# A change to a kernel

A Trainium2 kernel in raw Bass. Each change is traced through the code before it is run; then its result is given, and at the end why.

## The inputs

From the reference program:

~~~python
D_MODEL = 1024
BATCH = 1
SEQ = 512
DEPTH = 1
CTX_LEN = 256
GRID_W = 64
D_MIX = D_MODEL
D_ATTN = D_MIX // 2
D_CONV = D_MIX - D_ATTN
HEAD_DIM = 64
N_Q_HEADS = D_ATTN // HEAD_DIM
N_KV_HEADS = 2
GROUP = N_Q_HEADS // N_KV_HEADS
ROPE_AXIS_DIM = HEAD_DIM // 2
ROPE_THETA = 10000.0
Q_BLOCK = 128
CONV_WIDTH = 31
CONV_PAD = (CONV_WIDTH - 1) // 2
EPS = 1e-6
Q_LO, Q_HI = 0, D_ATTN
K_LO, K_HI = Q_HI, Q_HI + N_KV_HEADS * HEAD_DIM
V_LO, V_HI = K_HI, K_HI + N_KV_HEADS * HEAD_DIM
ZA_LO, ZA_HI = V_HI, V_HI + D_ATTN
GLU_LO, GLU_HI = ZA_HI, ZA_HI + 2 * D_CONV
ZC_LO, ZC_HI = GLU_HI, GLU_HI + D_CONV
D_IN = ZC_HI
N_MIXERS = 2
MIX_WIDTH = 3 * D_MODEL // 4
MEM_WIDTH = D_MODEL - MIX_WIDTH
MEM_HEADS = 4
MEM_HEAD_DIM = MEM_WIDTH // MEM_HEADS
MEM_TOKENS = 256
RWKV_HEADS = MIX_WIDTH // HEAD_DIM
DECAY_LORA = 64
ICLR_LORA = 64
GATE_LORA = 128
RWKV_COLS = 3 * MIX_WIDTH + DECAY_LORA + ICLR_LORA + GATE_LORA
RWKV_IN = RWKV_COLS + MEM_WIDTH
D_FF = 4 * D_MODEL
def setup_inputs(seed=0):
    out = dict(first_inputs(seed))
    for name, value in second_inputs(seed + 1).items():
        if name != "x":
            out[name + "_2"] = value
    return out
def setup_inputs(seed=0):
    import zlib
    import numpy as np
    out = dict(_drawn_inputs(seed))
    spreads = {}
    factors = {'ctx': 3.117,
     'b_mod': 2.964,
     'q_norm_w': 8.0,
     'k_norm_w': 8.0,
     'conv_b': 7.034,
     'conv_ln_w': 3.613,
     'conv_ln_b': 8.0,
     'b_pw': 5.864,
     'mem_norm_g_2': 8.0,
     'mem_q_norm_g_2': 8.0,
     'mem_k_norm_g_2': 8.0,
     'rw_w2_2': 4.837,
     'rw_a0_2': 3.578,
     'rw_k_k_2': 11.239,
     'rw_lnx_g_2': 11.696,
     'rw_lnx_b_2': 55.264,
     'norm_ffn_g_2': 3.637,
     'rw_r_k_2': 3.107}
    for name, (base, spread) in spreads.items():
        noise = np.random.default_rng([zlib.crc32(name.encode()), seed]).standard_normal(out[name].shape)
        drawn = base * np.exp(spread * noise) if base else spread * noise
        out[name] = jnp.asarray(drawn.astype(out[name].dtype))
    for name, factor in factors.items():
        out[name] = (out[name] * factor).astype(out[name].dtype)
    return out
~~~

## The kernel

This version passes the check below. Parts that the changes do not touch are left out, as marked.

~~~python
from contextlib import ExitStack
import numpy as np
import concourse.bass as bass
from concourse import mybir
F32 = mybir.dt.float32
F32R = mybir.dt.float32r
ALU = mybir.AluOpType
ACT = mybir.ActivationFunctionType
AX = mybir.AxisListType.X
P = 128
D = 1024
DK = D // P
S = 512
SC = 256
SM = 256
DH = 64
NQ = 4
# ... lines 18 to 23 left out
NP = 6
C = 64
NC = S // C
G = 4
PARITIES = 2
HEADS = 2
# ... lines 30 to 38 left out
KK_LEAST = 1e-24
KK_SCALE = 2.0 ** 16
# ... lines 41 to 81 left out
TAT = {}
# ... lines 83 to 88 left out
EARLY_BEFORE = {"a0": 0, "g0": 1, "a1": 2, "g1": 3}
IN_BLOCKS = ([f"{x}{i}" for i in range(CK) for x in "ag"] + ["k", "v"] + [f"q{j}" for j in range(NQ)]
             + [f"zc{i}" for i in range(CK)] + [f"za{j}" for j in range(NQ)])
BLOCKS = ([n for k in range(DK)
           for n in [f"shift{k}", f"scale{k}"] + [x for x in EARLY if EARLY_BEFORE[x] == k]]
# ... lines 94 to 113 left out
OWN_BUFFERS = 6
# ... lines 115 to 120 left out
    return f"{x}_{p + 2}" if p + 2 < NP else {"k": "qm0", "r": "qm1"}[x]
def beside_level(p, b):
    last = {LEVELS[0]: ["gm"], LEVELS[1]: ["gv"], LEVELS[3]: ["gg"]}.get(b, []) if p else []
    following = {LEVELS[1]: ["v"], LEVELS[3]: ["bon"]}.get(b, []) if p + 1 < NP else []
    return [f"{x}_{p - 1}" for x in last] + [f"{x}_{p + 1}" for x in following]
QZ_BLOCKS = [f"q{j}" for j in range(NQ)] + [f"zc{i}" for i in range(CK)] + [f"za{j}" for j in range(NQ)]
CTX_TILE = 5
# ... lines 128 to 133 stand in the diff
        if k < DK:
            o.append((f"m{k}", 1, 4 + k % 2))
    def modulated_turn(k):
        if k < DK:
            o.append((f"mt{k}", 1, 6 + k % 2))
    for k in range(2):
        modulated(k)
        modulated_turn(k)
    for k in range(DK):
        for late in range(2):
            o.extend((x, 1, EARLY.index(x)) for x in early_parts(k)[late] if EARLY_BEFORE[x] == k)
            if not late:
                modulated(k + 2)
        modulated_turn(k + 2)
        if k == DK - 2:
            o.append(("ctx_sum", 1, 6))
# ... lines 150 to 156 stand in the diff
        if n == 0:
            add("v_hi")
        elif n <= NQ:
            add(f"hs{1 + n}", f"rot{n}")
    for u in range(STEPS + VALUE_LAG):
        if u < STEPS:
            for h in range(2):
                o.append((f"s{u}_{h}", 2, 2 * h))
        t, v = u - TURN_LAG, u - VALUE_LAG
        for h in range(2):
            if 0 <= t < STEPS:
                for x in range(2):
                    o.append((f"pt{t}_{h}_{x}", 1, 4 + x))
            if h == 0 and v >= 0 and v % QT == 0:
                o.append((f"o{v // QT}", 1, 6))
        if u == STEPS + VALUE_LAG - 1:
            o.append((f"spread{NQ - 1}", 1, 2))
        if u in BESIDE_ATTENTION and BESIDE_ATTENTION[u][1] == 0:
            o.append((BESIDE_ATTENTION[u][0], 1, 7))
    add(*(f"out{m}" for m in range(5)), "mem_sum", *(f"out{m}" for m in range(5, DK)))
    add("kmem0", "h1_sum", "kmem1", "wdad", "hs6", "gd", "hs7")
# ... lines 178 to 185 stand in the diff
            aside(f"e{i}")
        if 0 <= i - MAHEAD < MUNITS:
            aside(f"et{i - MAHEAD}")
        v = i - MAHEAD - 1
        if v >= 0 and v % 8 == 0:
            o.append((f"mo{v // 8}", 1, 7))
    add(*(f"{x}_0" for x in "kwAr"), "vmem", "v_0", "kks_0", "bon_0", *(f"{x}_1" for x in "wAkr"), "kks_1")
    for p in range(NP):
        final = p == NP - 1
        if final:
            side_banks[0] = (4, 5, 6)
            side[0] = 0
        o.extend([(f"nf_{p}", 2, 0), (f"na_{p}", 2, 2), (f"ka_{p}", 2, 6)])
        o.extend((f"{x}_{p}", 1, n) for n, x in zip((0, 1, 4, 5), ("ta", "tb", "tk", "tv")))
        for n, b in enumerate(LEVELS):
            first = n % 2 * 2
            o.extend((f"y{b}_{p}_{h}", 1, first + h) for h in range(HEADS))
# ... lines 203 to 209 left out
            if b != LEVELS[-1]:
                o.extend((f"x{b}_{p}_{h}", 2, (first + 2 * h + 2) % 4) for h in range(HEADS))
            else:
                o.extend((f"xf_{p}_{h}", 1, 2 + h) for h in range(HEADS))
            if final:
                memory_unit(2 * n + 1)
        o.extend((f"wu_{p}_{h}", 1, h) for h in range(HEADS))
        if not final:
            aside(beside_chain(p, "k"))
        o.append((f"gr_{p}", 2, 2))
        o.append((f"f_{p}", 2, 0))
        o.append((f"yu_{p}", 2, 4 if final else 6))
        if final:
            side_banks[0] = (6, 3)
        for n in CHAIN:
# ... lines 225 to 227 left out
            o.append((f"h_{p}_{n}", 1, n % 2))
            if n == CHAIN[0]:
                o.append((f"yh_{p}", 1, 2))
            if n == G and p == NP - 2:
                o.append(("hs8", 1, 3))
        if p + 2 < NP:
            aside(f"kks_{p + 2}")
        elif not final:
            aside("hs9")
    for n, x in enumerate(("gm", "gv", "gg")):
        memory_unit(MU_CHAIN + len(CHAIN) + n)
        o.append((f"{x}_{NP - 1}", 1, n % 2))
    memory_unit(MU_CHAIN + len(CHAIN) + 3)
    rotation[0] = None
    add(*(f"mix{m}" for m in range(DK)))
    for h in range(HALVES):
        add(*(n for m in range(h * FH_TILES, (h + 1) * FH_TILES) for n in [f"up{m}"] + ["h2_sum"] * (m == 0)), *(f"down{h}_{m}" for m in range(DK)))
    return o
def tiles(name):
# ... lines 247 to 252 stand in the diff
        return 4
    return 2 if kind.startswith("o") and kind[1:].isdigit() else 1
def psum_plan():
# ... lines 256 to 261 stand in the diff
        for b in range(here, here + n):
            if last[b] is not None and last[b] not in before:
                before.append(last[b])
            last[b] = name
        assert name not in plan, name
        plan[name] = (here, n, fulls[here], frees[here], before)
        at = here + n
    return plan
def last_product(block):
    if block.startswith("gate"):
        return "gate_m" if int(block[4:]) >= DK - 2 else None
    if block.startswith("shift") or block.startswith("scale"):
# ... lines 274 to 276 left out
def build(nc, small, tables, xT, ctxT, memT, weights, saved, outT):
    plan = psum_plan()
    with ExitStack() as ctx:
# ... lines 280 to 295 left out
        CAT = sb("mixed", P, DK, S)
        TB = sb("tables_sb", P, NTAB)
# ... lines 298 to 302 left out
        HS = sb("head_squares", P, 2, S)
        HR = sb("head_rstd", P, 2, S)
# ... lines 305 to 307 left out
        T1, T2 = T12[:, 0, :], T12[:, 1, :]
# ... lines 309 to 313 left out
        psum = ctx.enter_context(nc.psum_tensor("psum", [P, 8 * S], F32))
# ... lines 315 to 323 left out
        SQ = region(0, DK, S)
        CV = region(4 * S, CK, S)
        CTX = region(12 * S, DK, SC)
        PT = region(8 * S, TURNED, SKEYS)
        at = 16 * S
# ... lines 329 to 342 left out
        CTS = [region(at, S), region(14456 - S, S)]; at += S
        MODROW = T1
        CTXSQ = region(16 * S, DK, SC)
        at = 0
# ... lines 347 to 351 left out
        K0, R0, V0, LG, EL, BV0 = (region(at + i * S, S) for i in range(6)); at += 6 * S
# ... lines 353 to 355 left out
        BV = [BV0, TB[:, TAT["cos"][0]:TAT["cos"][0] + S]]
        half = at
        TM, TAM, WU = (region(half + i * 2 * S, G, HEADS, 2 * C) for i in range(3))
        at = half + 6 * S
# ... lines 360 to 379 left out
        CATL = over("mixed_low", "work", half, P, DK, S)
# ... lines 381 to 383 left out
        MEMW = CAT[:].rearrange("p a b -> p (a b)").rearrange("p (a b) -> p a b", a=len(MEMORY_BLOCKS))
        WH = [over("in_weights_high", "work", 0, P, 2, D)]
        WL = [over("in_weights_low", "work", DK * S, P, 2, D)]
        WH.append(over("out_weights_high", "work", 0, P, 2, D))
        WL.append(over("out_weights_low", "work", 16 * S, P, 2, D))
        WH.append(over("pair_weights_high", "ring", 2 * D, P, 2, D))
        WL.append(over("pair_weights_low", "ring", 4 * D, P, 2, D))
        WH.append(over("weights_high", "work", 2 * FH_TILES * S, P, 2, D))
        WL.append(over("weights_low", "work", 2 * FH_TILES * S + 2 * D, P, 2, D))
# ... lines 393 to 400 left out
        assert half + DK * S <= 2 * FH_TILES * S and 2 * FH_TILES * S + 4 * D <= WORKW
        ROOMS = [region(20600 + i * D, D) for i in range(2)] + [region(4 * S + i * D, D) for i in range(2)]
        ROOMS += [region(14456, D), KVM[:]] + [x[:].rearrange("p a b -> p (a b)") for x in (HS, HR, SG)]
        def room_of(b):
            return ring[:, SLOT[b], :] if SLOT[b] < RING else ROOMS[SLOT[b] - RING]
        def col(name, i=0, rows=slice(0, P)):
            return SV[rows, AT[name] + i:AT[name] + i + 1]
        def cols(name, i, n):
            return SV[:, AT[name] + i:AT[name] + i + n]
        def tab(name):
            return TB[:, TAT[name][0]:TAT[name][0] + TAT[name][1]]
        def mask(name, *times):
            m = tab(name)
            for _ in times:
                m = m[:, None]
# ... lines 416 to 421 stand in the diff
            return bank(name).rearrange("p (h k c t) -> p h k c t", h=HEADS, k=2, c=G)
        def by_parity(name):
            return bank(name).rearrange("p (q n) -> p q n", q=PARITIES)
        NEG = SMALLT[:, 0:12]
        KA1 = SMALLT[:, 12:18]
        MU1 = SMALLT[:, 18:38]
        SILU_C = SILU[:].rearrange("p (k w) -> p k w", k=DK)
        QN8, MQN8 = SMALLT[:, 38:39], SMALLT[:, 39:40]
        SILU_E = SMALLT[:, 54:70]
        NEGMAX, ROWSUM, ROWINV = (SMALLT[:, 72 + 4 * i:76 + 4 * i] for i in range(3))
# ... lines 432 to 477 left out
        def bank(name, w=None, rows=slice(0, P)):
            b, n = plan[name][:2]
            return psum[rows, b * S:b * S + (w or n * S)]
# ... lines 481 to 501 left out
        def full_inc(ins, name):
            ins.then_inc(full[plan[name][0]], 1)
        def free_inc(ins, name):
            ins.then_inc(free[plan[name][0]], 1)
# ... lines 506 to 515 left out
        heads = ([("kx", (k_ready, 1)), ("kc", is_free("kc"))] + [(f"q{j}", (q_ready, j + 1)) for j in range(NQ)]
# ... lines 517 to 564 left out
        def _(pool):
# ... lines 566 to 570 left out
            for p in range(NP):
# ... lines 572 to 576 left out
                pool.tensor_tensor(KD[p % 2], k3, l3, ALU.mult).then_inc(kd_ready, 1)
        @block.tensor
        def _(pe):
            order = iter(psum_order())
            def take(name, w=None, rows=slice(0, P)):
                assert next(order)[0] == name, name
                for before in plan[name][4]:
                    pe.wait_ge(*is_free(before))
                return bank(name, w, rows)
# ... lines 586 to 589 left out
            def sum_over(name, src, n, w, each=None):
                out = take(name, w)
                for k in range(n):
                    if each:
                        pe.wait_ge(each[0], each[1] + k)
                    last = pe.matmul(out, tab("ones"), src(k), start=k == 0, stop=k == n - 1)
                full_inc(last, name)
            def project(block_name, name, src, w=S, each=None):
                wt = loaded(block_name)
                out = take(name, w)
                for k in range(DK):
                    if each:
                        pe.wait_ge(each[0], each[1] + k)
                    last = pe.matmul(out, wt[:, k * P:(k + 1) * P], src(k), start=k == 0, stop=k == DK - 1)
                full_inc(last, name)
            def split_product(block_name, out, high, low, order=range(DK), first=True, last=True, each=None):
# ... lines 606 to 608 left out
                for n, k in enumerate(order):
                    if each:
                        each(n, k)
                    wh, wl = (w[:, k * P:(k + 1) * P] for w in wsplit(q))
                    pe.matmul(out, wh, high(k), start=first and n == 0, stop=False)
                    pe.matmul(out, wh, low(k), start=False, stop=False)
                    ins = pe.matmul(out, wl, high(k), start=False, stop=last and n == len(order) - 1)
                return ins
            def in_product(block_name, name, each=None):
                full_inc(split_product(block_name, take(name), lambda k: UH[:, k, :], lambda k: UL[:, k, :],
# ... lines 619 to 627 stand in the diff
            def modulation(g, lo, hi):
                if lo == 0:
                    outs[g] = take(f"{g}_m")
                for k in range(lo, hi):
                    wt = loaded(f"{g}{k}")
                    for half in range(2):
                        group_at = (2 * half + k % 2) * GROUP_COLS
                        ins = pe.matmul(outs[g][group_at:group_at + GROUP_COLS, :], SILU_C[:, k, :],
                                        wt[:, half * S:(half + 1) * S], start=k < 2, stop=k >= DK - 2)
                        if k >= DK - 2:
                            full_inc(ins, f"{g}_m")
                    if k < DK - 2:
                        ins.then_inc(mod_block_used, 1)
            def modulation_turn(g, rows):
                pe.wait_ge(*is_free(f"{g}_m"))
                out = take(f"{g}_t", 2 * DK)
                for k in range(DK // 2):
                    last = pe.matmul(out[:, 4 * k:4 * k + 4], rows[:, k * P:(k + 1) * P], tab("pick"), start=True, stop=True)
                full_inc(last, f"{g}_t")
            outs = {}
            def modulated(k):
                if k >= DK:
                    return
                out = take(f"m{k}", P)
                wts = [loaded(f"{g}{k}") for g in ("shift", "scale")]
                for kk in range(DK):
                    for half, wt in enumerate(wts):
                        group_at = (2 * half + kk % 2) * GROUP_COLS
                        ins = pe.matmul(out[group_at:group_at + GROUP_COLS, :], SILU_C[:, kk, :],
                                        wt[:, kk * P:(kk + 1) * P], start=kk < 2, stop=kk >= DK - 2)
                        if kk >= DK - 2:
                            full_inc(ins, f"m{k}")
            def modulated_turn(k):
# ... lines 661 to 663 left out
                one(f"mt{k}", MODROW[:, k % 2 * P:(k % 2 + 1) * P], tab("pick"), 4)
            def early_products(k, names):
                for x in names:
                    first = EARLY_BEFORE[x]
                    if first == k:
                        outs[x] = take(x)
                    ins = split_product(x, outs[x], lambda k: UH[:, k, :], lambda k: UL[:, k, :],
                                        order=range(0 if first == k else k, k + 1), first=first == k,
# ... lines 672 to 680 left out
            for k in range(DK):
                first, second = early_parts(k)
# ... lines 683 to 732 left out
            def beside_attention(i):
# ... lines 734 to 750 left out
                for k in range(lo, hi):
                    if name == "cmean":
                        pe.wait_ge(conv_out, CK if k == CK - 1 else CK - 1)
                        weight, src = tab("ones"), CV[:, k, :]
                    elif name == "cvar":
                        pe.wait_ge(conv_sq, 1)
                        weight, src = tab("ones"), SQ[:, k, :]
                    else:
                        pe.wait_ge(conv_act, k + 1)
                        at = (n % 2 * CK + k) * P
                        weight, src = wt[:, at:at + P], CV[:, k, :]
# ... lines 762 to 840 left out
            one("h1_sum", tab("ones"), SQ1[:, 0, :])
# ... lines 842 to 847 left out
            for x in ("wdad", "gd"):
                full_inc(split_product(x, take(x), lambda k: UHX[:, k, :], lambda k: UL[:, k, :],
                                       each=pair_tile if x == "wdad" else None), x)
                head_sums(6 if x == "wdad" else 7, SM)
            def memory_unit(i):
                if i < MUNITS:
                    j, h, qt = i // 8, i // 4 % 2, i % 4
                    pe.wait_ge(*is_free(f"qm{j}"))
                    one(f"e{i}", QM[rows(h), j, qt * P:(qt + 1) * P], KMEM[rows(h), j, :], SM)
# ... lines 857 to 861 left out
                if v >= 0:
                    j, h, qt = v // 8, v // 4 % 2, v % 4
                    if v % 8 == 0:
                        outs["mo"] = take(f"mo{j}")
                    pe.wait_ge(*is_free(f"et{v}"))
                    for t in range(MT):
                        last = pe.matmul(outs["mo"][h * DH:(h + 1) * DH, qt * P:(qt + 1) * P],
                                         VMEM[:, t, (2 * j + h) * DH:(2 * j + h + 1) * DH],
                                         MPT[:, v % 2, t * P:(t + 1) * P], start=t == 0, stop=t == MT - 1)
                    if v % 8 == 7:
                        full_inc(last, f"mo{j}")
            def project_part(name, lo, hi):
                x = name[0]
                if lo == 0:
                    outs[x] = take(name)
                last = split_product(name, outs[x], lambda k: UHX[:, k, :], lambda k: UL[:, k, :], order=range(lo, hi),
                                     first=lo == 0, last=hi == DK)
                if hi == DK:
                    full_inc(last, name)
            def low_rank(p):
                pe.wait_ge(low_used, 1)
                for h, x in enumerate("wA"):
# ... lines 884 to 896 stand in the diff
            def gate_low_rank(p):
                pe.wait_ge(sig_out, sig_at["gd_sig"][0] + 1)
                one(f"gg_{p}", SV[:, G2_AT + p * P:G2_AT + (p + 1) * P], SGD)
            def turn_pairs(name, src):
                out = take(name).rearrange("p (c n) -> p c n", c=G)
                for c in range(G):
                    last = pe.transpose(out[:, c, :], src[:, 2 * c:2 * c + 2, :], tab("ident"))
                full_inc(last, name)
            QH = [(q, h) for q in range(PARITIES) for h in range(HEADS)]
            def flipped_products(p):
                a, b = AR[p % 2][:, 0], B[p % 2]
                take(f"nf_{p}")
                out = flipped(f"nf_{p}")
                for k, (x, y) in enumerate(((b, a), (a, b))):
                    for c in range(G):
                        for q, h in QH:
                            ins = pe.matmul(out[rows(1 - q), h, k, c, :], x[rows(h), 2 * c + q, :],
                                            y[rows(h), 2 * c + q, :], start=True, stop=True)
                            if (k, c) == (1, G - 1):
                                full_inc(ins, f"nf_{p}")
            def key_products(name, p, x):
                take(name)
                out = by_head(name)
                for c in range(G):
                    for q, h in QH:
                        ins = pe.matmul(out[rows(q), h, c], x[rows(h), 2 * c + q, :],
                                        AR[p % 2][rows(h), :, 2 * c + q, :], start=True, stop=True)
                        if c == G - 1:
                            full_inc(ins, name)
            def times_inverse(name, h):
                out = take(name, G * C).rearrange("p (c t) -> p c t", c=G)
                for c in range(G):
                    for q in range(PARITIES):
                        ins = pe.matmul(out[rows(q), c, :], NT[rows(1 - q), h, c, :], XN[rows(1 - q), h, c, :],
                                        start=True, stop=True)
                        if c == G - 1:
                            full_inc(ins, name)
            def inverse_update(name, h):
                take(name)
# ... lines 936 to 1118 left out
            for m in range(DK):
                full_inc(split_product(f"mix{m}", take(f"mix{m}"), lambda k: CATH[:, k, :], lambda k: CATL[:, k, :],
                                       order=CAT_ORDER, each=mixed_tile if m == 0 else None), f"mix{m}")
            for h in range(HALVES):
                for m in range(h * FH_TILES, (h + 1) * FH_TILES):
                    full_inc(split_product(f"up{m}", take(f"up{m}"), lambda k: UH[:, k, :], lambda k: UL[:, k, :],
                                           each=normed_tile if m == 0 else None), f"up{m}")
                    if m == 0:
                        pe.wait_ge(tiles_summed, 2)
                        one("h2_sum", tab("ones"), SQ2[:, 0, :])
                for m in range(DK):
                    out = take(f"down{h}_{m}")
                    for b in range(DOWN_BLOCKS):
                        def hidden_tile(n, k):
                            pe.wait_ge(h_low, h * FH_TILES + b * DK + n + 1)
                        ins = split_product(f"down{h}_{m}_{b}", out, lambda k: FH[:, b * DK + k, :],
                                            lambda k: FL[:, b * DK + k, :], first=b == 0, last=b == DOWN_BLOCKS - 1,
# ... lines 1136 to 1138 left out
                    full_inc(ins, f"down{h}_{m}")
        @block.scalar
        def _(act):
            steps = [0]
            def link(ins):
                steps[0] += 1
                ins.then_inc(act_step, 1)
# ... lines 1146 to 1152 stand in the diff
                sigmoid_start(name, src, bias, scale, rows)
                sigmoid_end(name, out, rows)
            def sigmoid_start(name, src, bias=0.0, scale=-1.0, rows=slice(0, P)):
                n, exp_done = sig_at[name]
                if n >= 2 and sigmoids[n - 2][2] is not None:
                    act.wait_ge(*sigmoids[n - 2][2])
                act.activation(SG[rows, n % 2, :], src, ACT.Exp, bias=bias, scale=scale).then_inc(exp_done[0], 1)
            def sigmoid_end(name, out=None, rows=slice(0, P)):
# ... lines 1161 to 1163 left out
                link(act.activation(e, e, ACT.Ln))
                act.activation(e if out is None else out, e, ACT.Exp, scale=-1.0).then_inc(sig_out, 1)
# ... lines 1166 to 1168 left out
            def head_squares(name, w=S, weight=None, rot_before=None):
                n = head_at[name]
                act.wait_ge(*is_full(name))
                act.activation(HS[:, n % 2, 0:w], bank(name, w), ACT.Square).then_inc(head_sq, 1)
                if weight is not None:
                    if rot_before is not None:
                        act.wait_ge(*is_free(rot_before))
                    free_inc(act.activation(QW[:, 0:w], bank(name, w), ACT.Copy, scale=weight), name)
            def head_rstd(name, w=S):
                n = head_at[name]
                if n >= 2:
                    act.wait_ge(*heads[n - 2][1])
                rms(f"hs{n}", HR[:, n % 2, 0:w], w, 1.0 / DH, EPS, head_rs)
            def copy_out(name, out, w=None, src=None):
                act.wait_ge(*is_full(name))
                free_inc(act.activation(out, bank(name, w) if src is None else src, ACT.Copy), name)
            act.preload_act_table_set("natural_log_exp_and_others")
            act.wait_ge(small_in, 16)
            act.activation(SILU_E, cols("cc", 0, 2 * DK), ACT.Exp, scale=-1.0).then_inc(c_exp, 1)
            act.wait_ge(c_den, 1)
            link(act.activation(SILU_E, SILU_E, ACT.Ln))
            act.activation(SILU_E, SILU_E, ACT.Exp, scale=-1.0).then_inc(c_sig, 1)
# ... lines 1191 to 1193 left out
            def weights_high(q):
                first = q < OWN_BUFFERS or group(q) != group(q - 2)
# ... lines 1196 to 1216 left out
            def modulated_high(k):
# ... lines 1218 to 1220 left out
                act.activation(UH[:, k, :], U[:, k, :], ACT.Identity, bias=MOD[:, 0, k, 0:1]).then_inc(u_high, 1)
# ... lines 1222 to 1236 left out
            def first_taps(i):
# ... lines 1238 to 1242 left out
                act.activation(CTS[i % 2], GLU[:, i, 1:1 + S], ACT.Copy, scale=w[1]).then_inc(conv_begun, 1)
# ... lines 1244 to 1281 left out
            def exp_scores(i, out, name, w):
                free_inc(act.activation(out, bank(name, w), ACT.Exp,
                                        bias=NEGMAX[:, i % 4:i % 4 + 1],
# ... lines 1285 to 1321 left out
            for k in OUT_ORDER:
# ... lines 1323 to 1325 left out
                act.activation(OUTH[:, k, :], CAT[:, k, :], ACT.Copy).then_inc(out_high, 1)
# ... lines 1327 to 1346 left out
            def shift_start(name, n, out):
                act.wait_ge(*is_full(name))
                act.activation(out, bank(name), ACT.Copy, scale=MU1[:, n:n + 1]).then_inc(partial, 1)
# ... lines 1350 to 1367 left out
            def values_out(p):
                copy_out(f"yu_{p}", CAT[:, p, :].rearrange("p (c q t) -> p q c t", c=G, q=PARITIES),
                         src=by_parity(f"yu_{p}")[:, :, 0:G * C].rearrange("p q (c t) -> p q c t", c=G))
# ... lines 1371 to 1375 left out
            def pair_inputs(p):
# ... lines 1377 to 1387 left out
                act.activation(LG, LG, ACT.Exp, scale=DECAY).then_inc(exps_done, 1)
                act.wait_ge(*is_free(f"k_{p}"))
                if p:
                    act.wait_ge(*is_full(f"kks_{p - 1}"))
                act.activation(HS[:, 0, :], K0, ACT.Square, scale=col("k_k", p)).then_inc(kk_sq, 1)
                shift_start(f"r_{p}", MU_PAIR + 3 * p + 1, R0)
            def key_norm(p):
                act.wait_ge(*is_free(f"kks_{p}"))
                link(act.activation(HR[:, 0, :], HR[:, 0, :], ACT.Ln, scale=KK_SCALE))
                act.activation(HR[:, 0, :], HR[:, 0, :], ACT.Exp, scale=-0.5,
                               bias=float(0.5 * np.log(KK_SCALE))).then_inc(kk_rs, 1)
            def pair_values(p):
                if p:
                    act.wait_ge(*is_full(f"tv_{p - 1}"))
                    act.wait_ge(*is_free(f"bon_{p - 1}"))
                shift_start(f"v_{p}", MU_PAIR + 3 * p + 2, V0)
            def gn_squares(p):
                act.wait_ge(*is_free(f"gm_{p}"))
                act.activation(HS[:, 1, :], CAT[:, p, :], ACT.Square).then_inc(gn_sq, 1)
# ... lines 1407 to 1416 left out
            for p in range(NP):
# ... lines 1418 to 1423 left out
                for b in LEVELS:
                    if b == LEVELS[3]:
                        copy_out(f"mv_{p}", TAM[:, :, :, C:2 * C],
                                 src=bank(f"mv_{p}").rearrange("p (h c t) -> p c h t", c=G, h=HEADS))
# ... lines 1428 to 1447 left out
            def mixed_high(k):
                act.activation(CATH[:, k, :], CAT[:, k, :], ACT.Copy).then_inc(cat_high, 1)
# ... lines 1450 to 1466 left out
            for q in range(SPLIT_AT["mix0"], len(SPLIT)):
                name = SPLIT[q - 1]
                if name.startswith("mix"):
# ... lines 1470 to 1472 left out
                    act.activation(UH[:, m, :], X[:, m, :], ACT.Copy, scale=col("g_ffn", m)).then_inc(u_high, 1)
# ... lines 1474 to 1485 left out
        def _(vec):
# ... lines 1487 to 1493 left out
            def scaled_sum(out, a, scalar, b, op=ALU.mult):
                return vec.scalar_tensor_tensor(out=out, in0=a, scalar=scalar, in1=b, op0=op, op1=ALU.add)
# ... lines 1496 to 1504 left out
            def add_squares(tiles, m, ready):
# ... lines 1506 to 1508 left out
                ins = vec.tensor_tensor(tiles[:, 0, :], tiles[:, 0, :], tiles[:, m, :], ALU.add)
# ... lines 1510 to 1519 left out
            vec.tensor_scalar(MU1, cols("mu", 0, 20), -1.0, 1.0, ALU.mult, ALU.add).then_inc(consts_ready, 1)
# ... lines 1521 to 1524 left out
            vec.tensor_tensor(SILU_C[:, :, 0:2], cols("cc", 0, 2 * DK).rearrange("p (k w) -> p k w", k=DK),
                              SILU_E.rearrange("p (k w) -> p k w", k=DK), ALU.mult).then_inc(c_ready, 1)
# ... lines 1527 to 1571 left out
            def convolve(i, lo, hi):
                sums = (CV[:, i, :], CTS[i % 2])
                if lo == OWN_TAPS:
                    vec.wait_ge(conv_begun, i + 1)
                for t in range(lo, hi):
                    if t >= OWN_TAPS + 2:
                        vec.wait_ge(vec_step, steps[0] - 1)
                    scaled_sum(sums[t % 2], GLU[:, i, t:t + S], col("conv_w", i * TAPS + t), sums[t % 2]).then_inc(vec_step, 1)
# ... lines 1580 to 1590 left out
            def queries(j):
# ... lines 1592 to 1594 left out
                vec.tensor_tensor(QD[:, j, :], T1, HR[:, j % 2, :], ALU.mult).then_inc(q_ready, 1)
# ... lines 1596 to 1604 left out
            for n, x in enumerate(IN_BLOCKS):
# ... lines 1606 to 1615 left out
                if x == "k":
# ... lines 1617 to 1619 left out
                    vec.tensor_tensor(KTT[:, SC:SKEYS], T1, HR[:, 0, :], ALU.mult).then_inc(k_ready, 1)
# ... lines 1621 to 1636 left out
            def row_max(i, name, w):
                vec.wait_ge(*is_full(name))
                one = slice(i % 4, i % 4 + 1)
                vec.tensor_reduce(NEGMAX[:, one], bank(name, w), AX, ALU.max, negate=True).then_inc(negmax, 1)
            def divide(i, name, probs):
                vec.wait_ge(*is_free(name))
                one = slice(i % 4, i % 4 + 1)
                link(vec.reciprocal(ROWINV[:, one], ROWSUM[:, one]))
                vec.tensor_scalar(probs, probs, ROWINV[:, one], None, ALU.mult).then_inc(probs_scaled, 1)
# ... lines 1646 to 1650 left out
            def times_inverse_sums(j, x):
                vec.wait_ge(*is_full(f"spread{j}"))
                ins = vec.tensor_tensor(x, bank(f"spread{j}"), x, ALU.mult)
# ... lines 1654 to 1659 left out
            for u in range(STEPS + VALUE_LAG):
# ... lines 1661 to 1690 left out
                if u in (13, 14):
                    for n in (2 * u - 26, 2 * u - 25):
                        s = sigmoid_of(f"conv{n}")
                        vec.tensor_tensor(CV[:, n, :], CV[:, n, :], s, ALU.mult).then_inc(conv_act, 1)
# ... lines 1695 to 1744 left out
            denominator("wd", slice(0, DH))
            vec.tensor_copy(TZ[DH:P, :], T1[DH:P, :])
            s = sigmoid_of("wd", slice(0, DH))
            vec.tensor_scalar(TZ[0:DH, :], s, 2.0, -1.0, ALU.mult, ALU.add).then_inc(low_used, 1)
            free_inc(shift_end("gd", 2, MU_GD, T2), "gd")
            weights_low(SPLIT_AT["gd"] + 2)
            denominator("gd_sig")
            for i in range(2):
                vec.wait_ge(head_rs, 7 + i)
                free_inc(scaled_product(KMEM[:, i, :], bank(f"kmem{i}", SM), col("mkn"), HR[:, i, 0:SM]), f"kmem{i}")
            def memory_queries(i):
                vec.wait_ge(head_rs, 9 + i)
                free_inc(scaled_product(QM[:, i, :], bank(f"qm{i}"), MQN8, HR[:, i, :]), f"qm{i}")
            def memory_heads(j):
                vec.wait_ge(*is_full(f"mo{j}"))
                free_inc(vec.tensor_copy(CAT[:, NP + j, :], bank(f"mo{j}")), f"mo{j}")
# ... lines 1761 to 1767 left out
            def pair_input(p, x):
                i = "krv".index(x)
                free_inc(shift_end(f"{x}_{p}", 3 + 3 * p + i, MU_PAIR + 3 * p + i, (K0, R0, V0)[i]), f"{x}_{p}")
# ... lines 1771 to 1775 left out
            def running_sums(p):
# ... lines 1777 to 1779 left out
                link(vec.tensor_tensor_scan(LG, tab("reset"), EL, 0.0, ALU.mult, ALU.add))
                vec.tensor_tensor(T1, LG, EL, ALU.subtract).then_inc(scan_done, 1)
            def changed_key(p):
                vec.wait_ge(sig_out, sig_at[f"A_{p}"][0] + 1)
                link(vec.tensor_scalar(QW[:], AV, col("k_a", p), KA1[:, p:p + 1], ALU.mult, ALU.add))
                vec.wait_ge(*is_free(f"k_{p}"))
                link(vec.tensor_tensor(QW[:], QW[:], K0, ALU.mult))
                vec.wait_ge(*is_free(f"r_{p}"))
# ... lines 1788 to 1794 stand in the diff
                    vec.wait_ge(gn_done, p - 1)
                vec.wait_ge(*is_full(f"bon_{p}"))
                free_inc(vec.tensor_tensor(BV[p % 2], bank(f"bon_{p}"), V0, ALU.mult), f"bon_{p}")
            def decayed_r(p):
                vec.wait_ge(exps_done, p + 1)
                vec.tensor_copy(ELC[p % 2], EL[:, C - 1:S:C])
                if p >= 2:
                    vec.wait_ge(*is_full(f"ka_{p - 2}"))
                vec.tensor_tensor(AR[p % 2][:, 1], chunks(R0), chunks(EL), ALU.mult).then_inc(r_ready, 1)
            def unit_key(p):
                vec.wait_ge(kk_rs, p + 1)
                scaled_product(KKN, K0, col("k_k", p), HR[:, 0, :]).then_inc(key_step, 1)
            def decayed_a(p):
# ... lines 1808 to 1810 left out
                vec.scalar_tensor_tensor(out=AR[p % 2][:, 0], in0=chunks(KKN), scalar=-1.0, in1=chunks(T1),
                                         op0=ALU.mult, op1=ALU.mult).then_inc(key_step, 1)
            def decayed_b(p):
                vec.wait_ge(key_step, 3 * p + 2)
                vec.tensor_tensor(KKN, KKN, AV, ALU.mult).then_inc(key_step, 1)
                vec.wait_ge(key_step, 3 * p + 3)
                if p >= 2:
                    vec.wait_ge(*is_full(f"tb_{p - 2}"))
# ... lines 1819 to 1825 stand in the diff
                link(scaled_product(o, o, col("lnx_g", p), HR[:, 1, :]))
                scaled_sum(o, o, col("lnx_b", p), BV[p % 2], ALU.add).then_inc(gn_done, 1)
            def gate(p):
                o = CAT[:, p, :]
                vec.wait_ge(gn_done, p + 1)
                vec.wait_ge(*is_full(f"gg_{p}"))
                free_inc(vec.tensor_tensor(o, bank(f"gg_{p}"), o, ALU.mult), f"gg_{p}")
            def mixed_low(n):
                k = CAT_ORDER[n]
                vec.wait_ge(cat_high, n + 1)
                vec.tensor_tensor(CATL[:, k, :], CAT[:, k, :], CATH[:, k, :].bitcast(F32), ALU.subtract
# ... lines 1837 to 1856 left out
            for p in range(NP):
                vec.wait_ge(*is_full(f"nf_{p}"))
                vec.tensor_tensor(NT, flipped(f"nf_{p}")[:, :, 0], mask("before", HEADS, G), ALU.mult)
                free_inc(vec.tensor_tensor(XN, flipped(f"nf_{p}")[:, :, 1], mask("m1", HEADS, G), ALU.mult), f"nf_{p}")
                vec.wait_ge(*is_full(f"na_{p}"))
                link(vec.tensor_tensor(XT, by_head(f"na_{p}")[:, :, :, 0], mask("m1t", HEADS, G), ALU.mult))
                x3 = XX.rearrange("p k (n t) -> p (k n) t", t=C)
                vec.tensor_tensor(x3, x3, mask("eye", 2 * NC), ALU.add).then_inc(x_first, 1)
                free_inc(vec.tensor_tensor(TM[:, :, :, C:2 * C].rearrange("p c h t -> p h c t"),
                                           by_head(f"na_{p}")[:, :, :, 1], mask("upto", HEADS, G), ALU.mult),
# ... lines 1867 to 1878 left out
                        vec.tensor_tensor(MAK, by_head(f"ka_{p}")[:, :, :, 0], mask("before", HEADS, G), ALU.mult)
# ... lines 1880 to 1970 left out
            for q in range(SPLIT_AT["mix0"], len(SPLIT) + 1):
                name = SPLIT[q - 1]
                if name.startswith("mix"):
# ... lines 1974 to 1979 left out
                    vec.scalar_tensor_tensor(out=UL[:, m, :], in0=X[:, m, :], scalar=col("g_ffn", m),
                                             in1=UH[:, m, :].bitcast(F32), op0=ALU.mult, op1=ALU.subtract).then_inc(u_low, 1)
# ... lines 1982 to 2000 left out
def tables_of_shapes():
# ... lines 2002 to 2004 left out
    half = DH // 2
# ... lines 2006 to 2034 left out
def stationary(w, rows=None):
# ... lines 2036 to 2102 left out
        at = (A_AT if name[0] == "a" else G_AT) + int(name[1]) * P
# ... lines 2104 to 2107 left out
    two = np.concatenate
# ... lines 2109 to 2114 left out
    vec = {
        "norm_w": columns(a["norm_w"][0]), "b_shift": columns(b_mod[0:D]), "b_scale": columns(b_mod[D:2 * D]),
        "b_gate": columns(b_mod[2 * D:]), "qn": columns(two([a["q_norm_w"][0]] * 2)),
        "kn": columns(two([a["k_norm_w"][0]] * 2)), "conv_b": columns(a["conv_b"][0]),
        "ln_w": columns(a["conv_ln_w"][0]), "ln_b": columns(a["conv_ln_b"][0]), "b_pw": columns(a["b_pw"][0]),
        "conv_w": conv_w.T.reshape(CK, P, TAPS).transpose(1, 0, 2).reshape(P, -1),
# ... lines 2121 to 2141 left out
~~~

## The check

Each version is built for the chip and then run in the instruction-level simulator with its race detector on. The run must end, and the outputs must be finite and agree with the reference within bounds. A version can fail by a data race, a semaphore race, a deadlock, NaN or inf, wrong values, a read of memory that it has not written, or a refusal by the build. The simulator fills memory that was never written with NaN and refuses most reads of bytes that still belong to an earlier tile.

## Change 1, to the kernel above

~~~diff
--- before.py
+++ after.py
@@ -128,6 +128,9 @@
 def early_parts(k):
     at = [x for x in EARLY if EARLY_BEFORE[x] <= k]
     return (at[:-1], at[-1:]) if k else (at, [])
+QUARTER_SUMS = ([f"hs{n}" for n in (0, 2, 3, 4, 5)] + [f"kks_{p}" for p in range(2, NP)]
+                + [f"gm_{p}" for p in range(NP - 1)])
+HEAD_HALF = S // 2
 def psum_order():
     o = [("x_sum", 1, 2)]
     def modulated(k):
@@ -150,7 +153,7 @@
     o.extend((x, 1, 4 + n) for n, x in enumerate(IN_BLOCKS[len(EARLY):2 * CK]))
     rotation = [None]
     def add(*names):
-        o.extend((n, 1, rotation[0]) for n in names)
+        o.extend((n, 1 + (n in QUARTER_SUMS), rotation[0]) for n in names)
     add("kx", "kc", "hs0", "rot0", "hs1", "vx", "v_lo")
     for n, x in enumerate(QZ_BLOCKS):
         add(x)
@@ -178,8 +181,12 @@
     side = [0]
     def aside(*names):
         for n in names:
-            o.append((n, 1, side_banks[0][side[0] % len(side_banks[0])]))
-            side[0] += 1
+            if n in QUARTER_SUMS:
+                o.append((n, 2, side_banks[0][0]))
+                side[0] = 0
+            else:
+                o.append((n, 1, side_banks[0][side[0] % len(side_banks[0])]))
+                side[0] += 1
     side_banks = [(4, 5)]
     def memory_unit(i):
         if i < MUNITS:
@@ -247,6 +254,8 @@
     kind = name.split("_")[0]
     if kind in ("nf", "na", "ka", "gr", "f", "yu") or kind.startswith("x") and kind[1:].isdigit():
         return 4
+    if name in QUARTER_SUMS:
+        return 4
     if kind in ("xf", "mv", "wu", "h", "yh") and name.count("_") >= 1 or kind.startswith("y") and kind[1:].isdigit():
         return 2
     if name.endswith("_m") or name[0] == "m" and name[1:].isdigit():
@@ -256,6 +265,8 @@
     last, fulls, frees, at, plan = [None] * 8, [0] * 8, [0] * 8, 0, {}
     for name, n, pinned in psum_order():
         here = at % 8 if pinned is None else at % 8 % 7 if pinned == ROTATE_7 else pinned
+        if here + n > 8:
+            here = 0
         fulls[here] += tiles(name)
         frees[here] += 1
         before = []
@@ -416,6 +427,11 @@
             return m.to_broadcast([P, *times, C])
         def rows(half):
             return slice(half * DH, (half + 1) * DH)
+        def head_sum_parts(name):
+            out = by_parity(name)
+            first, second = slice(0, HEAD_HALF), slice(HEAD_HALF, S)
+            return [(slice(0, P), first, out[:, 0, 0:HEAD_HALF])] + [
+                (rows(h), second, out[rows(1 - h), 1, 0:HEAD_HALF]) for h in range(HEADS)]
         def by_head(name):
             return bank(name).rearrange("p (h c k t) -> p h c k t", h=HEADS, c=G, k=2)
         def flipped(name):
@@ -619,9 +635,20 @@
                                        each=each), name)
             def one(name, stationary, moving, w=S):
                 full_inc(pe.matmul(take(name, w), stationary, moving, start=True, stop=True), name)
+            def quarter_sums(name, src):
+                take(name)
+                out = by_parity(name)
+                for half in range(2):
+                    cols = slice(half * HEAD_HALF, (half + 1) * HEAD_HALF)
+                    for h in range(HEADS):
+                        full_inc(pe.matmul(out[rows((h + half) % 2), half, 0:HEAD_HALF], tab("heads")[rows(h), rows(h)],
+                                           src[rows(h), cols], start=True, stop=True), name)
             def head_sums(n, w=S):
                 pe.wait_ge(head_sq, n + 1)
-                one(f"hs{n}", tab("heads"), HS[:, n % 2, 0:w], w)
+                if f"hs{n}" in QUARTER_SUMS:
+                    quarter_sums(f"hs{n}", HS[:, n % 2, :])
+                else:
+                    one(f"hs{n}", tab("heads"), HS[:, n % 2, 0:w], w)
             def rotate(n, name):
                 pe.wait_ge(*is_free(name))
                 one(f"rot{n}", tab("rot"), QW[:])
@@ -884,13 +911,19 @@
                     one(f"{x}_{p}", SV[rows(h), LORA_AT + p * P:LORA_AT + (p + 1) * P], TZ[rows(h), :])
             def kk_sum(p):
                 pe.wait_ge(kk_sq, p + 1)
-                one(f"kks_{p}", tab("heads"), HS[:, 0, :])
+                if f"kks_{p}" in QUARTER_SUMS:
+                    quarter_sums(f"kks_{p}", HS[:, 0, :])
+                else:
+                    one(f"kks_{p}", tab("heads"), HS[:, 0, :])
             def bonus_sum(p):
                 pe.wait_ge(bonus_in, p + 1)
                 one(f"bon_{p}", tab("heads"), T2)
             def gn_mean(p):
                 pe.wait_ge(*is_free(f"yh_{p}"))
-                one(f"gm_{p}", tab("heads"), CAT[:, p, :])
+                if f"gm_{p}" in QUARTER_SUMS:
+                    quarter_sums(f"gm_{p}", CAT[:, p, :])
+                else:
+                    one(f"gm_{p}", tab("heads"), CAT[:, p, :])
             def gn_square(p):
                 pe.wait_ge(gn_sq, p + 1)
                 one(f"gv_{p}", tab("heads"), HS[:, 1, :])
@@ -1146,7 +1179,12 @@
                 act.wait_ge(act_step, steps[0])
             def rms(name, out, w, scale, eps, done):
                 act.wait_ge(*is_full(name))
-                free_inc(act.activation(out, bank(name, w), ACT.Ln, bias=eps, scale=scale), name)
+                if name in QUARTER_SUMS:
+                    for part, cols, sums in head_sum_parts(name):
+                        ins = act.activation(out[part, cols], sums, ACT.Ln, bias=eps, scale=scale)
+                    free_inc(ins, name)
+                else:
+                    free_inc(act.activation(out, bank(name, w), ACT.Ln, bias=eps, scale=scale), name)
                 act.wait_ge(*is_free(name))
                 act.activation(out, out, ACT.Exp, scale=-0.5).then_inc(done, 1)
             def sigmoid(name, src, out=None, bias=0.0, scale=-1.0, rows=slice(0, P)):
@@ -1788,7 +1826,12 @@
                 scaled_product(T2, R0, col("r_k", p), QW[:]).then_inc(bonus_in, 1)
             def least_norm(p):
                 vec.wait_ge(*is_full(f"kks_{p}"))
-                free_inc(vec.tensor_scalar(HR[:, 0, :], bank(f"kks_{p}"), KK_LEAST, None, ALU.max), f"kks_{p}")
+                if f"kks_{p}" in QUARTER_SUMS:
+                    for part, cols, sums in head_sum_parts(f"kks_{p}"):
+                        ins = vec.tensor_scalar(HR[part, 0, cols], sums, KK_LEAST, None, ALU.max)
+                    free_inc(ins, f"kks_{p}")
+                else:
+                    free_inc(vec.tensor_scalar(HR[:, 0, :], bank(f"kks_{p}"), KK_LEAST, None, ALU.max), f"kks_{p}")
             def bonus(p):
                 vec.wait_ge(*is_free(f"v_{p}"))
                 if p >= 2:
@@ -1819,7 +1862,12 @@
                 vec.tensor_tensor(B[p % 2], chunks(KKN), chunks(LG), ALU.mult).then_inc(ab_ready, 1)
             def gn_centre(p):
                 vec.wait_ge(*is_full(f"gm_{p}"))
-                free_inc(scaled_sum(CAT[:, p, :], bank(f"gm_{p}"), -1.0 / DH, CAT[:, p, :]), f"gm_{p}")
+                if f"gm_{p}" in QUARTER_SUMS:
+                    for part, cols, sums in head_sum_parts(f"gm_{p}"):
+                        ins = scaled_sum(CAT[part, p, cols], sums, -1.0 / DH, CAT[part, p, cols])
+                    free_inc(ins, f"gm_{p}")
+                else:
+                    free_inc(scaled_sum(CAT[:, p, :], bank(f"gm_{p}"), -1.0 / DH, CAT[:, p, :]), f"gm_{p}")
             def gn_finish(p):
                 o = CAT[:, p, :]
                 vec.wait_ge(gn_rs, p + 1)
~~~

### Trace

1. The hunks in order.
 - `QUARTER_SUMS` names hs0, hs2–hs5, kks_2–kks_5 and gm_0–gm_4; `HEAD_HALF` is 256.
 - `add` gives those names two banks.
 - `aside` pins them to `side_banks[0][0]` with n=2 and resets `side[0]`.
 - `tiles` returns 4 for them.
 - `psum_plan` moves a tile to bank 0 when `here + n > 8`.
 - `head_sum_parts` gives three readable pieces.
 - `quarter_sums` replaces one K=128 matmul by four 64x64 ones, each with `full_inc`; `head_sums`, `kk_sum` and `gn_mean` call it.
 - `rms`, `least_norm` and `gn_centre` read in three pieces, with `free_inc` on the last.

2. Do the four products cover the sum? `out[rows((h + half) % 2), half, 0:HEAD_HALF]` with stationary `tab("heads")[rows(h), rows(h)]`. For half 0, h=0 writes partitions 0–63 of bank 0 and h=1 writes 64–127, for columns 0–255. For half 1, h=0 writes 64–127 of bank 1 and h=1 writes 0–63, for columns 256–511. The former `tab("heads")` sums each 64-row head (the `1.0 / DH` scale fits), so its off-diagonal blocks are zero and dropping them loses nothing.

3. Do the readers undo the crossing? The first piece is `out[:, 0, 0:256]` on all partitions into columns 0–255. The second pieces go to `rows(h)` from `out[rows(1 - h), 1, 0:256]`, and head h of half 1 sits in rows 1-h. Every destination element is written once, and every byte read was written by a matmul. Values agree.

4. Is a bank shared by two row tiles in flight a conflict? In bank 0, row tile 0 writes quadrants 0–1 and row tile 1 writes quadrants 2–3; bank 1 has them crossed. The Trainium skill's PSUM page puts the collision of two row tiles at one bank × quadrant, and `first_mm` clears only the written quadrants. No two of the four products share a bank × quadrant, so neither a collision nor a cleared bit arises.

5. Counts. Four `full_inc` on `full[first bank]` match `tiles` = 4, tested before the later branches. The second bank's counters are not advanced, and the plan does not count them: `fulls[here]` only. `before` gathers the last holders of both banks, and `last[b] = name` covers both, so a later tile at the second bank waits on the pair's free. `frees[here] += 1` meets one `free_inc`, on the third piece. ScalarE and VectorE queues are strict FIFO, and each piece touches separate bytes, so nothing inside the trio needs a wait. The following in-place Exp in `rms` waits `is_free(name)`, raised by the last piece.

6. Operand rules. Second pieces read PSUM at partition 64 and write SBUF at 0, or the reverse. In `gn_centre`, in0 is PSUM `rows(1-h)` and in1 is `CAT[rows(h)]`. The skill's VectorE page restricts start quadrants of two SBUF inputs; here one input is PSUM, and only one, with an immediate scalar. `least_norm` has a single tensor input. Writes are to SBUF. Starts 0 and 64 are tile positions. The dtype of `CAT` looks like plain fp32 (`CATH` is the bitcast one), so the matmul is as before. Legal on what is printed.

7. Name shadowing: `cols` becomes local in `quarter_sums`, `rms`, `least_norm` and `gn_centre`; none of these calls the function `cols`. `rows` remains the build-level function in each. It closes.

8. Rotation, walked: after g3 at bank 7, kx 0, kc 1, hs0 2–3, rot0 4, hs1 5, vx 6, v_lo 7, q0 0, v_hi 1, q1 2, hs2 3–4, rot1 5, q2 6, hs3 would be 7–8 and so goes to 0–1, rot2 2, q3 3, hs4 4–5, rot3 6, zc0 7, hs5 0–1, rot4 2, zc1 3, zc2 4, zc3 5, za0 6, za1 7, za2 0, za3 1. Does a take wait on something later? hs3 waits q0 and v_hi; q0 is freed by the QW copy that follows rot0's release, and v comes before q0 in IN_BLOCKS. q3 waits hs2, hs4 waits hs2 and rot1, hs5 waits hs3, rot4 waits rot2, zc1 waits q3. Each holder belongs to an earlier head or projection. The v_hi consumer's line is left out; its place before q1's rstd is the natural one.

9. Side banks, middle pair, with mv taken at `LEVELS[2]` and w, A at `LEVELS[-1]`: tk 4, tv 5, gm 4–5, gv 4, v 5, mv 4, gg 5, bon 4, w 5, A 4, k 5, r 4, kks 4–5. Before the change the alternation was, in pair 1, gm 4, gv 5, v 4, mv 5, gg 4, bon 5, w 4, A 5, k 4, r 5, kks 4. New waits: gm_{p-1} needs tv_p free as well as tk_p, and kks_{p+2} needs r_{p+2} free as well as k_{p+2}. gv waiting gm is already implied by `gn_squares`, which waits `is_free(gm)`.

10. Could kks wait on r in a circle? ScalarE issues the kk Square before `shift_start(f"r_{p}"...)`, and neither waits kks_p. VectorE's `changed_key` waits r's release and `least_norm` follows in definition order; the calls themselves are left out. A cycle would need `least_norm` ahead of `pair_input(p, "r")`, which nothing printed shows.

11. Could gm wait on tv in a circle? tv_p's copy is in left-out lines; tk and tv are taken together before the levels, and the gm reader belongs to level 0. A cycle needs the tv copy behind work that waits for gm_{p-1}, which is not shown.

12. Final pair: `side_banks` is (4, 5, 6) and gm_4 takes 4–5. If e0 is taken first at bank 4, gm_4 waits for e0's exp, which `row_max` and `exp_scores` precede in the same slot order. Lines 203–209 are left out. gm_5 is outside the list and stays a single bank, and kks_4 and kks_5 are emitted at p=2 and p=3 with (4, 5). No pair reaches the (6, 3) setting.

13. Weighing. Values, counts, bank ownership and operands close on printed lines. What remains is a possible slot cycle through the added waits on tv_p, r_{p+2} and e0, whose engine orders are partly left out. The riskiest new access is the crossed read `out[rows(1 - h), 1, 0:HEAD_HALF]`, closed by the matching `rows((h + half) % 2)` and the four-count full wait. The forecast is that the check passes, with deadlock the next likeliest.

Verdict before the run: it passes the check (chance of passing: 77 in 100).

### Result

The version passed the check. It also gave the right result on a Trainium2 chip.

## Why change 1 passed

A near version failed with a data race:

~~~text
PsumBankConflict: PSUM bank conflict (core 0): PE WRITE(psum) and the earlier PE WRITE(psum) both use PSUM bank 2, partitions 64-95, and nothing orders them: the earlier instruction is PE instruction #374 and engine PE is only synchronized with PE instructions through #364. PSUM collision: two Tensor Engine matmuls from different row tiles (stationary operands at SBUF partitions 64 and 0, tiling mode 64x64) write the same PSUM bank quadrant (partitions 64-127 and 64-127) without ordering. The PE array runs different row tiles of one tiling mode concurrently; on trn2 this is NRT error 1004 (PSUM_COLLISION) at 4 or more fp32 columns per matmul and silently wrong sums at 1-2 columns.
[cut]
~~~

From that version to this one (the hunks that bear on the fault; 8 others are left out):

~~~diff
--- before.py
+++ after.py
@@ -151,5 +154,5 @@
     rotation = [None]
     def add(*names):
-        o.extend((n, 1, rotation[0]) for n in names)
+        o.extend((n, 1 + (n in QUARTER_SUMS), rotation[0]) for n in names)
     add("kx", "kc", "hs0", "rot0", "hs1", "vx", "v_lo")
     for n, x in enumerate(QZ_BLOCKS):
@@ -179,6 +182,10 @@
     def aside(*names):
         for n in names:
-            o.append((n, 1, side_banks[0][side[0] % len(side_banks[0])]))
-            side[0] += 1
+            if n in QUARTER_SUMS:
+                o.append((n, 2, side_banks[0][0]))
+                side[0] = 0
+            else:
+                o.append((n, 1, side_banks[0][side[0] % len(side_banks[0])]))
+                side[0] += 1
     side_banks = [(4, 5)]
     def memory_unit(i):
@@ -422,8 +429,8 @@
             return slice(half * DH, (half + 1) * DH)
         def head_sum_parts(name):
-            out = bank(name)
+            out = by_parity(name)
             first, second = slice(0, HEAD_HALF), slice(HEAD_HALF, S)
-            return [(slice(0, P), first, out[:, first])] + [
-                (rows(h), second, out[rows(1 - h), second]) for h in range(HEADS)]
+            return [(slice(0, P), first, out[:, 0, 0:HEAD_HALF])] + [
+                (rows(h), second, out[rows(1 - h), 1, 0:HEAD_HALF]) for h in range(HEADS)]
         def by_head(name):
             return bank(name).rearrange("p (h c k t) -> p h c k t", h=HEADS, c=G, k=2)
@@ -630,13 +637,14 @@
                 full_inc(pe.matmul(take(name, w), stationary, moving, start=True, stop=True), name)
             def quarter_sums(name, src):
-                out = take(name)
+                take(name)
+                out = by_parity(name)
                 for half in range(2):
                     cols = slice(half * HEAD_HALF, (half + 1) * HEAD_HALF)
                     for h in range(HEADS):
-                        full_inc(pe.matmul(out[rows((h + half) % 2), cols], tab("heads")[rows(h), rows(h)],
+                        full_inc(pe.matmul(out[rows((h + half) % 2), half, 0:HEAD_HALF], tab("heads")[rows(h), rows(h)],
                                            src[rows(h), cols], start=True, stop=True), name)
             def head_sums(n, w=S):
                 pe.wait_ge(head_sq, n + 1)
-                if w == S:
+                if f"hs{n}" in QUARTER_SUMS:
                     quarter_sums(f"hs{n}", HS[:, n % 2, :])
                 else:
~~~

The riskiest point is the crossed second half. In `quarter_sums`, half 0 with h=1 uses a stationary operand at partition 64 and writes partitions 64–127. Half 1 with h=0 uses one at partition 0 and writes 64–127 too. No wait separates them.

The near version wrote `out[rows((h + half) % 2), cols]` with `out = take(name)`, one bank for all 512 columns. Its message reports exactly this: stationary operands at 64 and 0, mode 64x64, both on partitions 64–127 of bank 2. The pair is likely those two products of `hs0`, since kx 0, kc 1 puts `hs0` at bank 2.

This version writes `out[rows((h + half) % 2), half, 0:HEAD_HALF]` through `by_parity`, so half 1 goes to the next bank. `1 + (n in QUARTER_SUMS)` and `o.append((n, 2, side_banks[0][0]))` reserve it. Each bank then gets one row tile per 64-partition half. The deciding rule, in the message and on the Trainium skill's PSUM page, is that different row tiles of one tiling mode must not write one bank quadrant unordered.

The second bank's earlier holder is waited for through `plan[name][4]`. The readers undo the crossing with `out[rows(1 - h), 1, 0:HEAD_HALF]`.

The trace in hindsight. The forecast was right. Step 4 decided it: the two row tiles occupy opposite partition halves of each bank, crossed between the two banks, which avoids the conflict the near version met. Steps 2, 3 and 5 close the values, the four-count `full_inc` and the ownership of the second bank. Recounting the rotation of step 8 gives the same banks, `hs3` wrapping to 0–1 included.

One detail of step 9 does not hold in every middle pair. Before the change, pair 0 has no gm, gv or gg and takes eight side tiles (v, mv, bon, w, A, k, r, kks), so `side[0]` is even when pair 1 begins. Pair 1 takes eleven, so the former list for pair 2 starts with gm 5, gv 4, and ends with r 4, kks 5. So in pair 2 `gm_{p-1}` already waited on tv_p, and there the added wait is the one on tk_p. The added wait of kks on r stands, and the verdict is not touched.

Steps 9 to 12 rested partly on left-out lines: the chain order, the tv copy, the call order of `least_norm` and the placing of e0. The run settles their open doubt, since no cycle over the added bank waits arose. Step 6 guessed the dtype of `CAT`; the build accepted the operands.

To carry over. When one matmul is split into row-tiled products whose outputs cross partition halves, list stationary start partition, bank and output quadrants for each product. Check that no two different row tiles of one tiling mode share a bank quadrant without a wait or an explicit drain.
